# Reordering of the hand-over from the output projection through layer norm 1 to the first gate/up chunk: spare weight buffers, tile order, and per-token-tile transposes

A Trainium2 kernel in raw Bass, reviewed for correctness before it was run.

## The reference

~~~python
import jax
import jax.numpy as jnp
from jax import lax
import numpy as np
D_MODEL = 2048
BATCH = 1
SEQ = 512
DEPTH = 1
D_MIX = D_MODEL
W_POOL = D_MIX // 4
W_CONV = D_MIX // 4
W_DSA = D_MIX // 4
W_NSA = D_MIX - W_POOL - W_CONV - W_DSA
HEAD_DIM = 128
POOL_WINDOWS = (2, 4, 8, 16)
N_POOL_GROUPS = len(POOL_WINDOWS)
POOL_GROUP = W_POOL // N_POOL_GROUPS
CONV_WIDTH = 31
DSA_HEADS = W_DSA // HEAD_DIM
IDX_HEADS = 8
IDX_DIM = 64
DSA_TOPK_MAX = 256
NSA_HEADS = W_NSA // HEAD_DIM
NSA_CMP_BLOCK = 32
NSA_CMP_STRIDE = 16
NSA_SEL_BLOCK = 64
NSA_SEL_TOPK = 16
NSA_WINDOW = 512
Q_BLOCK = 128
D_FF = ((8 * D_MODEL + 3 * 256 - 1) // (3 * 256)) * 256
DN_ALPHA = (2 * DEPTH) ** 0.25
DN_BETA = (8 * DEPTH) ** -0.25
ATTN_SCALE = HEAD_DIM ** -0.5
IDX_SCALE = (IDX_HEADS * IDX_DIM) ** -0.5
IN_SIZES = (
    W_POOL,
    W_CONV, W_CONV,
    W_DSA, HEAD_DIM, HEAD_DIM,
    IDX_HEADS * IDX_DIM, IDX_DIM, IDX_HEADS,
    W_NSA,
    HEAD_DIM, HEAD_DIM,
    HEAD_DIM, HEAD_DIM,
    HEAD_DIM, HEAD_DIM,
    NSA_HEADS * 3,
)
IN_OFFSETS = tuple(int(v) for v in np.cumsum(IN_SIZES)[:-1])
D_IN = int(sum(IN_SIZES))
kernel_name = 'hybrid_pool_conv_dsa_nsa_deepnorm'
def _alibi_slopes():
    n = DSA_HEADS + NSA_HEADS
    s = np.power(2.0, -8.0 * np.arange(1, n + 1) / n).astype(np.float32)
    return jnp.asarray(s[0::2]), jnp.asarray(s[1::2])
def _layernorm(x, g, b, eps=1e-5):
    xf = x.astype(jnp.float32)
    mu = jnp.mean(xf, axis=-1, keepdims=True)
    var = jnp.mean(jnp.square(xf - mu), axis=-1, keepdims=True)
    y = (xf - mu) * lax.rsqrt(var + eps) * g.astype(jnp.float32) + b.astype(jnp.float32)
    return y.astype(x.dtype)
def _masked_softmax(s, mask):
    s = jnp.where(mask, s, -jnp.inf)
    m = jnp.max(s, axis=-1, keepdims=True)
    m = jnp.where(jnp.isfinite(m), m, 0.0)
    e = jnp.where(mask, jnp.exp(s - m), 0.0)
    return e / jnp.maximum(jnp.sum(e, axis=-1, keepdims=True), 1e-30)
def _sweep_blocks(fn, n_tokens):
    n_blocks = n_tokens // Q_BLOCK
    out = lax.map(fn, jnp.arange(n_blocks) * Q_BLOCK)
    out = jnp.moveaxis(out, 0, 1)
    return out.reshape((out.shape[0], n_blocks * Q_BLOCK) + out.shape[3:])
def _pool_mixer(u, w, scale):
    B, S, _ = u.shape
    ug = u.astype(jnp.float32).reshape(B, S, N_POOL_GROUPS, POOL_GROUP)
    cs = jnp.cumsum(ug, axis=1)
    pos = jnp.arange(S)
    outs = []
    for gi, win in enumerate(POOL_WINDOWS):
        c = cs[:, :, gi]
        prev = jnp.pad(c, ((0, 0), (win, 0), (0, 0)))[:, :S]
        cnt = jnp.minimum(pos + 1, win).astype(jnp.float32)[None, :, None]
        outs.append((c - prev) / cnt - ug[:, :, gi])
    d = jnp.stack(outs, axis=2)
    y = jnp.einsum('bsgc,gcd->bsgd', d, w.astype(jnp.float32)).reshape(B, S, W_POOL)
    return (y * scale.astype(jnp.float32)).astype(u.dtype)
def _conv_module(a, gate, conv_w, conv_b, ln_g, ln_b, pw_w, pw_b):
    h = a * jax.nn.sigmoid(gate)
    hp = jnp.pad(h, ((0, 0), (CONV_WIDTH - 1, 0), (0, 0)))
    h = lax.conv_general_dilated(hp, conv_w[:, None, :], window_strides=(1,), padding='VALID',
                                 dimension_numbers=('NWC', 'WIO', 'NWC'),
                                 feature_group_count=W_CONV) + conv_b
    h = jax.nn.silu(_layernorm(h, ln_g, ln_b))
    return h @ pw_w + pw_b
def _dsa_attention(q, k, v, iq, ik, iw, slopes):
    B, S, _ = q.shape
    q = q.reshape(B, S, DSA_HEADS, HEAD_DIM)
    iq = iq.reshape(B, S, IDX_HEADS, IDX_DIM)
    iw = iw.astype(jnp.float32) * IDX_SCALE
    topk = min(DSA_TOPK_MAX, S // 4)
    s_pos = jnp.arange(S)
    b_ix = jnp.arange(B)[:, None, None]
    def block(t0):
        t_pos = t0 + jnp.arange(Q_BLOCK)
        qb = lax.dynamic_slice_in_dim(q, t0, Q_BLOCK, axis=1)
        iqb = lax.dynamic_slice_in_dim(iq, t0, Q_BLOCK, axis=1)
        iwb = lax.dynamic_slice_in_dim(iw, t0, Q_BLOCK, axis=1)
        logits = jnp.einsum('bthd,bsd->bths', iqb, ik).astype(jnp.float32)
        score = jnp.einsum('bths,bth->bts', jax.nn.relu(logits), iwb)
        score = jnp.where(s_pos[None, None, :] <= t_pos[None, :, None], score, -jnp.inf)
        _, idx = lax.top_k(score, topk)
        kg = k[b_ix, idx]
        vg = v[b_ix, idx]
        dist = (t_pos[None, :, None] - idx).astype(jnp.float32)
        a = jnp.einsum('bthd,btjd->bhtj', qb, kg).astype(jnp.float32) * ATTN_SCALE
        a = a - slopes[None, :, None, None] * dist[:, None]
        p = _masked_softmax(a, (dist >= 0)[:, None])
        return jnp.einsum('bhtj,btjd->bthd', p.astype(vg.dtype), vg)
    return _sweep_blocks(block, S).reshape(B, S, W_DSA)
def _compress_blocks(raw, blk_idx, pos, w1, w2):
    B = raw.shape[0]
    blocks = raw[:, blk_idx] + pos
    h = jax.nn.gelu(blocks.reshape(B, blk_idx.shape[0], -1) @ w1)
    return h @ w2
def _nsa_attention(q, ck, cv, sk, sv, wk, wv, g, pos_k, pos_v, k_w1, k_w2, v_w1, v_w2, slopes):
    B, S, _ = q.shape
    q = q.reshape(B, S, NSA_HEADS, HEAD_DIM)
    t_all = jnp.arange(S)
    n_cmp = (S - NSA_CMP_BLOCK) // NSA_CMP_STRIDE + 1
    starts = np.arange(n_cmp) * NSA_CMP_STRIDE
    blk_idx = starts[:, None] + np.arange(NSA_CMP_BLOCK)[None, :]
    ends = blk_idx[:, -1]
    k_cmp = _compress_blocks(ck, blk_idx, pos_k, k_w1, k_w2)
    v_cmp = _compress_blocks(cv, blk_idx, pos_v, v_w1, v_w2)
    cd = (t_all[:, None] - ends[None, :]).astype(jnp.float32)
    a = jnp.einsum('bthd,bcd->bhtc', q, k_cmp).astype(jnp.float32) * ATTN_SCALE
    a = a - slopes[:, None, None] * cd
    p_cmp = _masked_softmax(a, cd >= 0)
    o_cmp = jnp.einsum('bhtc,bcd->bthd', p_cmp.astype(v_cmp.dtype), v_cmp)
    n_sel = S // NSA_SEL_BLOCK
    sel_start = np.arange(n_sel) * NSA_SEL_BLOCK
    overlap = ((starts[:, None] < sel_start[None, :] + NSA_SEL_BLOCK)
               & (ends[:, None] >= sel_start[None, :])).astype(np.float32)
    imp = jnp.einsum('bhtc,cn->btn', p_cmp, overlap)
    t_blk = t_all // NSA_SEL_BLOCK
    j = jnp.arange(n_sel)
    forced = (j[None, :] == 0) | (j[None, :] == t_blk[:, None]) | (j[None, :] == t_blk[:, None] - 1)
    imp = jnp.where(forced[None], jnp.inf, imp)
    imp = jnp.where((j[None, :] <= t_blk[:, None])[None], imp, -jnp.inf)
    n_top = min(NSA_SEL_TOPK, n_sel)
    _, sel_idx = lax.top_k(imp, n_top)
    ks_b = sk.reshape(B, n_sel, NSA_SEL_BLOCK, HEAD_DIM)
    vs_b = sv.reshape(B, n_sel, NSA_SEL_BLOCK, HEAD_DIM)
    wk_p = jnp.pad(wk, ((0, 0), (NSA_WINDOW, 0), (0, 0)))
    wv_p = jnp.pad(wv, ((0, 0), (NSA_WINDOW, 0), (0, 0)))
    b_ix = jnp.arange(B)[:, None, None]
    in_blk = jnp.arange(NSA_SEL_BLOCK)
    win_off = jnp.arange(Q_BLOCK + NSA_WINDOW) - NSA_WINDOW
    def block(t0):
        t_pos = t0 + jnp.arange(Q_BLOCK)
        qb = lax.dynamic_slice_in_dim(q, t0, Q_BLOCK, axis=1)
        idx = lax.dynamic_slice_in_dim(sel_idx, t0, Q_BLOCK, axis=1)
        kg = ks_b[b_ix, idx].reshape(B, Q_BLOCK, n_top * NSA_SEL_BLOCK, HEAD_DIM)
        vg = vs_b[b_ix, idx].reshape(B, Q_BLOCK, n_top * NSA_SEL_BLOCK, HEAD_DIM)
        kpos = (idx[..., None] * NSA_SEL_BLOCK + in_blk).reshape(B, Q_BLOCK, -1)
        sd = (t_pos[None, :, None] - kpos).astype(jnp.float32)
        a = jnp.einsum('bthd,btjd->bhtj', qb, kg).astype(jnp.float32) * ATTN_SCALE
        a = a - slopes[None, :, None, None] * sd[:, None]
        o_slc = jnp.einsum('bhtj,btjd->bthd', _masked_softmax(a, (sd >= 0)[:, None]).astype(vg.dtype), vg)
        kw_b = lax.dynamic_slice_in_dim(wk_p, t0, Q_BLOCK + NSA_WINDOW, axis=1)
        vw_b = lax.dynamic_slice_in_dim(wv_p, t0, Q_BLOCK + NSA_WINDOW, axis=1)
        wpos = t0 + win_off
        wd = (t_pos[:, None] - wpos[None, :]).astype(jnp.float32)
        wmask = (wd >= 0) & (wd < NSA_WINDOW) & (wpos[None, :] >= 0)
        a = jnp.einsum('bthd,bkd->bhtk', qb, kw_b).astype(jnp.float32) * ATTN_SCALE
        a = a - slopes[:, None, None] * wd
        o_win = jnp.einsum('bhtk,bkd->bthd', _masked_softmax(a, wmask).astype(vw_b.dtype), vw_b)
        return jnp.stack([o_slc, o_win], axis=2)
    o_sw = _sweep_blocks(block, S)
    gates = jax.nn.sigmoid(g.reshape(B, S, NSA_HEADS, 3))
    o = gates[..., 0:1] * o_cmp + gates[..., 1:2] * o_sw[:, :, 0] + gates[..., 2:3] * o_sw[:, :, 1]
    return o.reshape(B, S, W_NSA)
def setup_inputs(seed: int = 0) -> dict:
    key = jax.random.key(seed)
    ks = jax.random.split(key, 24)
    L = DEPTH
    def nrm(k, shape, scale):
        return jax.random.normal(k, shape, jnp.float32) * scale
    return {
        'x': nrm(ks[0], (BATCH, SEQ, D_MODEL), 1.0),
        'w_in': nrm(ks[1], (L, D_MODEL, D_IN), D_MODEL ** -0.5),
        'w_out': nrm(ks[2], (L, D_MIX, D_MODEL), D_MIX ** -0.5 * DN_BETA),
        'pool_w': nrm(ks[3], (L, N_POOL_GROUPS, POOL_GROUP, POOL_GROUP), POOL_GROUP ** -0.5),
        'pool_scale': 1.0 + nrm(ks[4], (L, W_POOL), 0.1),
        'conv_w': nrm(ks[5], (L, CONV_WIDTH, W_CONV), CONV_WIDTH ** -0.5),
        'conv_b': nrm(ks[6], (L, W_CONV), 0.02),
        'conv_ln_g': 1.0 + nrm(ks[7], (L, W_CONV), 0.05),
        'conv_ln_b': nrm(ks[8], (L, W_CONV), 0.02),
        'conv_pw_w': nrm(ks[9], (L, W_CONV, W_CONV), W_CONV ** -0.5),
        'conv_pw_b': nrm(ks[10], (L, W_CONV), 0.02),
        'cmp_pos_k': nrm(ks[11], (L, NSA_CMP_BLOCK, HEAD_DIM), 0.1),
        'cmp_pos_v': nrm(ks[12], (L, NSA_CMP_BLOCK, HEAD_DIM), 0.1),
        'cmp_k_w1': nrm(ks[13], (L, NSA_CMP_BLOCK * HEAD_DIM, HEAD_DIM), (NSA_CMP_BLOCK * HEAD_DIM) ** -0.5),
        'cmp_k_w2': nrm(ks[14], (L, HEAD_DIM, HEAD_DIM), HEAD_DIM ** -0.5),
        'cmp_v_w1': nrm(ks[15], (L, NSA_CMP_BLOCK * HEAD_DIM, HEAD_DIM), (NSA_CMP_BLOCK * HEAD_DIM) ** -0.5),
        'cmp_v_w2': nrm(ks[16], (L, HEAD_DIM, HEAD_DIM), HEAD_DIM ** -0.5),
        'ln1_g': 1.0 + nrm(ks[17], (L, D_MODEL), 0.05),
        'ln1_b': nrm(ks[18], (L, D_MODEL), 0.02),
        'ln2_g': 1.0 + nrm(ks[19], (L, D_MODEL), 0.05),
        'ln2_b': nrm(ks[20], (L, D_MODEL), 0.02),
        'w_gate_up': nrm(ks[21], (L, D_MODEL, 2 * D_FF), D_MODEL ** -0.5),
        'w_down': nrm(ks[22], (L, D_FF, D_MODEL), D_FF ** -0.5 * DN_BETA),
    }
def reference(x, w_in, w_out, pool_w, pool_scale, conv_w, conv_b, conv_ln_g, conv_ln_b,
              conv_pw_w, conv_pw_b, cmp_pos_k, cmp_pos_v, cmp_k_w1, cmp_k_w2, cmp_v_w1, cmp_v_w2,
              ln1_g, ln1_b, ln2_g, ln2_b, w_gate_up, w_down):
    slopes_dsa, slopes_nsa = _alibi_slopes()
    for l in range(DEPTH):
        (u_pool, c_a, c_g, d_q, d_k, d_v, i_q, i_k, i_w,
         n_q, n_ck, n_cv, n_sk, n_sv, n_wk, n_wv, n_g) = jnp.split(x @ w_in[l], IN_OFFSETS, axis=-1)
        y_pool = _pool_mixer(u_pool, pool_w[l], pool_scale[l])
        y_conv = _conv_module(c_a, c_g, conv_w[l], conv_b[l], conv_ln_g[l], conv_ln_b[l],
                              conv_pw_w[l], conv_pw_b[l])
        y_dsa = _dsa_attention(d_q, d_k, d_v, i_q, i_k, i_w, slopes_dsa)
        y_nsa = _nsa_attention(n_q, n_ck, n_cv, n_sk, n_sv, n_wk, n_wv, n_g,
                               cmp_pos_k[l], cmp_pos_v[l], cmp_k_w1[l], cmp_k_w2[l],
                               cmp_v_w1[l], cmp_v_w2[l], slopes_nsa)
        mix = jnp.concatenate([y_pool, y_conv, y_dsa, y_nsa], axis=-1)
        x = _layernorm(DN_ALPHA * x + mix @ w_out[l], ln1_g[l], ln1_b[l])
        gate, up = jnp.split(x @ w_gate_up[l], 2, axis=-1)
        x = _layernorm(DN_ALPHA * x + (jax.nn.silu(gate) * up) @ w_down[l], ln2_g[l], ln2_b[l])
    return x
_drawn_inputs = setup_inputs
def setup_inputs(seed=0):
    import zlib
    import numpy as np
    out = dict(_drawn_inputs(seed))
    spreads = {}
    factors = {'conv_b': 8.0,
     'conv_ln_g': 6.256,
     'conv_ln_b': 24.303,
     'conv_pw_b': 8.0,
     'cmp_pos_k': 8.0,
     'cmp_pos_v': 7.445,
     'cmp_k_w1': 4.116,
     'cmp_k_w2': 4.119,
     'ln1_b': 2.731,
     'ln2_b': 2.875,
     'pool_scale': 3.813}
    for name, (base, spread) in spreads.items():
        noise = np.random.default_rng([zlib.crc32(name.encode()), seed]).standard_normal(out[name].shape)
        drawn = base * np.exp(spread * noise) if base else spread * noise
        out[name] = jnp.asarray(drawn.astype(out[name].dtype))
    for name, factor in factors.items():
        out[name] = (out[name] * factor).astype(out[name].dtype)
    return out
~~~

## The kernel before

This version passed the check below.

Parts that the change does not touch are left out, as marked.

~~~python
from collections import namedtuple
from contextlib import ExitStack
import numpy as np
import concourse.bass as bass
from concourse import mybir
F32 = mybir.dt.float32
F32R = mybir.dt.float32r
ALU = mybir.AluOpType
ACT = mybir.ActivationFunctionType
AX = mybir.AxisListType
P = 128
SEQ = 512
D_MODEL = 2048
KT = D_MODEL // P
TT = SEQ // P
D_FF = 5632
HEADS = 4
IDX_HEADS, IDX_DIM = 8, 64
TOPK = min(256, SEQ // 4)
CONV_WIDTH = 31
CMP_BLOCK, CMP_STRIDE = 32, 16
N_CMP = (SEQ - CMP_BLOCK) // CMP_STRIDE + 1
ALPHA = 2.0 ** 0.25
LN_EPS = 1e-5
ATTN_SCALE = float(P) ** -0.5
IDX_SCALE = float(IDX_HEADS * IDX_DIM) ** -0.5
SLOPES_DSA = [2.0 ** -(2 * h + 1) for h in range(HEADS)]
SLOPES_NSA = [2.0 ** -(2 * h + 2) for h in range(HEADS)]
MASKED = -1e30
PICKED = -3e38
SLAB = 2048
C_POOL, C_A, C_G, C_DQ, C_IQ, C_IK, C_NQ, C_NG = 0, 512, 1024, 1536, 2304, 2816, 2888, 4168
W_IKW, W_NG = IDX_DIM + IDX_HEADS, 3 * HEADS
N_IDX, N_IKWG, N_CONV, N_POOL, N_QKV = 0, 4, 5, 13, 17
N_IN = 33
N_OUT = 16
FF_CHUNKS = D_FF // P
FF_GROUPS = FF_CHUNKS // 4
S_IQ, S_IKWG, S_CONV, S_SPARE, S_POOL, S_DQ, S_DK, S_DV, S_NQ = 0, 4, 5, 9, 10, 14, 18, 19, 20
S_CK, S_CV, S_SK, S_SV, S_WK, S_WV = 24, 25, 26, 27, 28, 29
N_SLOTS = 30
CONV_OUT = [S_SPARE, S_CONV, S_CONV + 1, S_CONV + 2]
CONV_BANKS = [2, 3, 4, 5]
VEC_ROWS = CONV_WIDTH + 5
V_CB, V_LG, V_LB, V_PB, V_PS = range(CONV_WIDTH, VEC_ROWS)
UNITS = [(S_DQ + h, S_DK, S_DV, SLOPES_DSA[h]) for h in range(HEADS)]
for _h in range(HEADS):
    UNITS += [(S_NQ + _h, S_SK, S_SV, SLOPES_NSA[_h]), (S_NQ + _h, S_WK, S_WV, SLOPES_NSA[_h])]
N_UNITS = len(UNITS)
N_TILES = N_UNITS * TT
SLAB_OF = {S_POOL + g: N_POOL + g for g in range(4)}
SLAB_OF.update({S_DQ + s: N_QKV + s for s in range(16)})
T_SLOTS = [S_IQ, S_IQ + 1, S_IQ + 2, S_IQ + 3, S_IKWG, S_CONV + 3, S_CONV, S_CONV + 1]
RING = len(T_SLOTS)
EARLY = 6
TURN_LAG = EARLY
WEIGH_LAG = TURN_LAG + 2
OUT_LAG = WEIGH_LAG + 1
LO_LAG = OUT_LAG + 1
X1_BANKS = [0, 1, 2, 3, 4, 5, 0, 1, 2, 3, 6, 7, 0, 1, 2, 3]
SEL_OFF = [None, 0, 2 * P, 5 * P]
MIX_ORDER = [0, 1, 4, 5, 6, 7, 2, 3] + list(range(8, 16))
MIX_BANKS = [4, 5, 6, 7, 4, 5, 6, 7]
GRAN = SLAB // 2
HALF_TOKS = SEQ // 2
CHUNK_AT = (0, 7, 14, 29)
DOWN_AT = 21
PER_GROUP = 36
S_ORDER = ("s1", "s2", "s4", "s3")
TAIL_SLOTS = ((0, 22), (2, 22), (4, 83), (5, 83), (1, 22), (3, 22), (0, 23), (2, 23))
# ... lines 71 to 79 left out
def build(nc, x, w_in, w_out, pool_w, pool_scale, conv_w, conv_b, conv_ln_g, conv_ln_b, conv_pw_w,
          conv_pw_b, cmp_pos_k, cmp_pos_v, cmp_k_w1, cmp_k_w2, cmp_v_w1, cmp_v_w2, ln1_g, ln1_b,
          ln2_g, ln2_b, w_gate_up, w_down, out):
    with ExitStack() as ctx:
        def sb(name, shape, dt=F32, where=ctx):
            return where.enter_context(nc.sbuf_tensor(name, shape, dt))
        def sem(name):
            return ctx.enter_context(nc.semaphore(name))
        psum = ctx.enter_context(nc.psum_tensor("psum", [P, 8, SEQ], F32))
# ... lines 89 to 149 left out
        h23 = sb("h23", [P, 2, 2, SEQ], F32R, feed)
        gains, biases = (ln1_gain, ln2_gain), (ln1_bias, ln2_bias)
        x_nat = proj[:, 0:16, :].rearrange("p (i k) s -> p i (k s)", i=TT)
        vec_nat = sel[0:VEC_ROWS, 0:SEQ]
        pos_nat = sel[0:2 * CMP_BLOCK, SEQ:SEQ + P]
        later = cmp_p[:, 0:P]
        ones = cmp_p[:, P:2 * P]
        ik_high = blk[64:128, 0, 0:SEQ]
        relu_ring = pt[:, :, :].rearrange("p a b -> p (a b)")[:, 0:6 * SEQ].rearrange("p (r s) -> p r s", r=6)
        squares = relu_ring
        rstd_conv = proj[:, S_CONV + 3, :]
        tmp_a, tmp_b = blk[:, 0, 0:SEQ], blk[:, 0, SEQ:2 * SEQ]
        cmp_pre = proj[0:N_CMP, S_IKWG, 0:2 * P]
        cmp_pT = blk[0:N_CMP, :, :].rearrange("c a b -> c (a b)").rearrange("c (h s) -> c h s", h=HEADS)
        flat_1, flat_2 = (t[:, :, :, :].rearrange("p k a n -> p (k a n)") for t in (xs_1, xs_2))
        spare_slot = (flat_1[:, 0:SLAB], flat_1[:, SLAB:2 * SLAB])
        late = [(flat[:, at:at + GRAN], flat[:, at + GRAN:at + 2 * GRAN])
                for flat in (flat_1, flat_2) for at in (0, 2 * GRAN)]
        raw_slot = [raw[:, i // 2, (i % 2) * GRAN:(i % 2 + 1) * GRAN] for i in range(4)] + \
            [raw_c[:, i, :] for i in range(2)]
        def ring_hi(at):
            r = (at + 2) % 4
            return w_hi[:, r // 2, (r % 2) * GRAN:(r % 2 + 1) * GRAN]
        def ring_lo(at):
            r = (at + 2) % 4
            return w_lo[:, r // 2, (r % 2) * GRAN:(r % 2 + 1) * GRAN]
        def h_part(j, part):
            return (h01, h23)[j // 2][:, part, j % 2, :]
        kh = KT // 2
        s_hi = {"s1": xs_1[:, :, 0, :], "s2": xs_2[:, :, 0, :], "s4": xs_4[:, :, 0, :],
                "s3": act_hi[:, 0:kh, HALF_TOKS:SEQ]}
# ... lines 181 to 308 left out
        N_AUX = 2
        FF0 = N_IN + N_OUT
        TILES0 = 8
        def copied(eng, n):
            eng.wait_ge(bank_free[n % 2], n // 2 + 1)
        def tile_ready(eng, group, slab, i):
            if i < TT - 1:
                eng.wait_ge(tile_done, group * (TT - 1) + (i + 1))
            else:
                eng.wait_ge(slab_done, slab + 1)
        block = ctx.enter_context(nc.Block())
        @block.sync
        def _(sp):
            def load(slot, src, shape_k):
                dst = raw[:, slot, 0:shape_k * (SLAB // shape_k)].rearrange("p (k n) -> p k n", k=shape_k)
                nc.sync.dma_start(dst, src).then_inc(raw_loaded[slot], 16)
            def x_tile(i):
                nc.sync.dma_start(x_nat[:, i, :], x_dram[:, i, :]).then_inc(x_loaded[i], 16)
# ... lines 327 to 343 left out
            for n in (2, 3):
                sp.wait_ge(split_done, n - 1)
                load(n % 2, win[:, :, C_IQ + n * P:C_IQ + (n + 1) * P], KT)
            sp.wait_ge(split_done, N_IKWG - 1)
            ikwg = raw[:, 0, 0:KT * (W_IKW + W_NG)].rearrange("p (k n) -> p k n", k=KT)
            nc.sync.dma_start(ikwg[:, :, 0:W_IKW], win[:, :, C_IK:C_IK + W_IKW]).then_inc(raw_loaded[0], 16)
            nc.sync.dma_start(ikwg[:, :, W_IKW:], win[:, :, C_NG:C_NG + W_NG]).then_inc(raw_loaded[0], 16)
            with sp.Fori(0, 4) as c:
                sp.wait_ge(split_done, 2 * c + (N_CONV - 1))
                load(1, win[:, :, bass.ds(c * P + C_G, P)], KT)
                sp.wait_ge(split_done, 2 * c + N_CONV)
                load(0, win[:, :, bass.ds(c * P + C_A, P)], KT)
            def pairs(count, first, column):
                with sp.Fori(0, count) as c:
                    sp.wait_ge(split_done, 2 * c + (first - 1))
                    load(1, win[:, :, bass.ds(c * (2 * P) + column, P)], KT)
                    sp.wait_ge(split_done, 2 * c + first)
                    load(0, win[:, :, bass.ds(c * (2 * P) + (column + P), P)], KT)
            pairs(2, N_POOL, C_POOL)
# ... lines 363 to 365 left out
            def aux_load(name, src, k):
                dst = aux_weights[name].rearrange("p (k n) -> p k n", k=k)
                nc.sync.dma_start(dst, src).then_inc(aux_loaded[name], 16)
            sp.wait_ge(logit_done, 3 * IDX_HEADS)
            aux_load("v0", wv1[:, 0:16, :], 16)
            for a in range(N_AUX):
                sp.wait_ge(split_done, N_IN - 1 + a)
                load((N_IN + a) % 2, wk1[:, 16 * a:16 * a + 16, :], 16)
            sp.wait_ge(var_done, 1)
            aux_load("pw", conv_pw_w[0].rearrange("(k p) n -> p k n", p=P), 4)
            aux_load("pool", pool_w[0].rearrange("g c d -> c g d"), 4)
            sp.wait_ge(aux_used, 1)
            aux_load("v1", wv1[:, 16:32, :], 16)
            for m in range(2):
                sp.wait_ge(aux_used, (4, 2)[m])
                load((m + 1) % 2, wout[:, 4 * m:4 * m + 4, 0:SEQ], 4)
            for m in range(2, 4):
                sp.wait_ge(split_done, N_IN + m - 1)
                load((m + 1) % 2, wout[:, 4 * m:4 * m + 4, 0:SEQ], 4)
            sp.wait_ge(mix_split, 16)
            nc.sync.dma_start(acc[:, :, :], x_dram).then_inc(resid_loaded, 16)
            nc.sync.dma_start(ln1_gain[:, :], ln1_g.to_broadcast([P, D_MODEL])).then_inc(ln_loaded, 16)
            nc.sync.dma_start(ln1_bias[:, :], ln1_b.to_broadcast([P, D_MODEL])).then_inc(ln_loaded, 16)
            with sp.Fori(1, 4) as n:
                for kq in range(4):
                    sp.wait_ge(split_done, 4 * n + (N_IN + kq - 1))
                    load((kq + 1) % 2, wout[:, 4 * kq:4 * kq + 4, bass.ds(n * SEQ, SEQ)], 4)
            def gate_up(first, chunk):
                for u in range(2):
                    sp.wait_ge(split_done, first + (u - 1))
                    load((u + 1) % 2, wgu[:, :, bass.ds(chunk * P + u * D_FF, P)], KT)
            gate_up(FF0, 0)
            sp.wait_ge(split_done, FF0 + 2)
            gate_up(FF0 + 2, 1)
            def block_load(slot, k_half, column):
                dst = raw_slot[slot].rearrange("p (k n) -> p k n", n=P)
                nc.sync.dma_start(dst, wgu[:, k_half * kh:(k_half + 1) * kh, column]).then_inc(block_loaded[slot], 16)
            def load_b11(col, par):
                block_load(2 + par, 0, bass.ds(col, P))
            def load_b12(col, par):
                block_load(par, 0, bass.ds(col + D_FF, P))
            def load_b22(col):
                block_load(4, 1, bass.ds(col + D_FF, P))
            def load_b21(col):
                block_load(5, 1, bass.ds(col, P))
            def load_down(slot, group, d):
                dst = raw_slot[slot].rearrange("p (k n) -> p k n", n=SEQ)
                n, half = d // 2, d % 2
                nc.sync.dma_start(dst, wdown[:, bass.ds(group * 4 + 2 * half, 2), n * SEQ:(n + 1) * SEQ])\
                    .then_inc(block_loaded[slot], 16)
            def released(ch, e):
                sp.wait_ge(lo_ready, ch.q + e + 1)
            def down_released(g, d):
                sp.wait_ge(lo_ready, g * PER_GROUP + (DOWN_AT + d + 1))
            load_b22(2 * P)
            load_b21(2 * P)
            sp.wait_ge(split_done, FF0 + 3)
            load_b11(2 * P, 0)
            load_b11(3 * P, 1)
            sp.wait_ge(split_done, FF0 + 4)
            load_b12(2 * P, 0)
            load_b12(3 * P, 1)
# ... lines 428 to 486 left out
            load_down(3, last, 5)
            sp.wait_ge(lo_ready, tail_q + 1)
            load_down(0, last, 6)
            sp.wait_ge(lo_ready, tail_q + 2)
            load_down(2, last, 7)
            sp.wait_ge(gran_done, c43.q + 4)
            nc.sync.dma_start(ln2_gain[:, :], ln2_g.to_broadcast([P, D_MODEL])).then_inc(ln_loaded, 16)
            nc.sync.dma_start(ln2_bias[:, :], ln2_b.to_broadcast([P, D_MODEL])).then_inc(ln_loaded, 16)
            def store(i, ready, blocks):
                sp.wait_ge(y_ready[i], ready)
                cols = slice(blocks[0] * SEQ, (blocks[-1] + 1) * SEQ)
                nc.sync.dma_start(out_dram[:, i, cols], acc[:, i, cols]).then_inc(stored, 16)
            stores = ((0, 1, (0, 1, 2, 3)), (1, 1, (0, 1, 2, 3)), (2, 1, (0, 1, 2, 3)), (3, 1, (0,)), (3, 2, (1,)),
                      (3, 3, (2,)), (3, 4, (3,)))
            for i, ready, blocks in stores:
                store(i, ready, blocks)
            sp.wait_ge(stored, 16 * len(stores))
        @block.gpsimd
        def _(pool):
            nc.gpsimd.memset(ident[:, :], 0.0).then_inc(const_ready, 1)
            pool.wait_ge(const_ready, 1)
            nc.gpsimd.affine_select(out=ident[:, :], in_=ident[:, :], compare_op=ALU.not_equal, fill=1.0,
                                    base=0, pattern=[[-1, P]], channel_multiplier=1).then_inc(ident_ready, 1)
            def split(slot, loads, n, words=SLAB, dst=None, used=-1):
                hi, lo = dst or (w_hi[:, slot, 0:words], w_lo[:, slot, 0:words])
                pool.wait_ge(raw_loaded[slot], loads)
                if used == -1 and not (isinstance(n, int) and n < 2):
                    used = n - 1
                if not (isinstance(used, int) and used <= 0):
                    pool.wait_ge(slab_done, used)
                nc.gpsimd.sem_inc(split_begun, 1)
                nc.gpsimd.tensor_scalar(hi, raw[:, slot, 0:words], 1.0, 1.0, ALU.mult, ALU.mult)\
                    .then_inc(hi_done, 1)
                pool.wait_ge(hi_done, n + 1)
                nc.gpsimd.tensor_tensor(lo, raw[:, slot, 0:words], hi.bitcast(F32), ALU.subtract)\
                    .then_inc(split_done, 1)
            for h in range(2):
                cols = slice(h * (SLAB // 2), (h + 1) * (SLAB // 2))
# ... lines 525 to 572 left out
            def split_piece(m, c):
                slot, cols = (m + 1) % 2, slice(c * SLAB // 4, (c + 1) * SLAB // 4)
                n_piece = 4 * m + c + 1
                if c == 0:
                    pool.wait_ge(raw_loaded[slot], (even, odd)[slot] + 16)
                    pool.wait_ge(slab_done, N_IN)
                nc.gpsimd.tensor_scalar(w_hi[:, slot, cols], raw[:, slot, cols], 1.0, 1.0,
                                        ALU.mult, ALU.mult).then_inc(piece_hi, 1)
# ... lines 581 to 584 left out
                    pool.wait_ge(piece_lo, n_piece)
                    nc.gpsimd.sem_inc(hi_done, 1)
                    nc.gpsimd.sem_inc(split_done, 1)
            pool.wait_ge(gates_ready, 1)
            for g in range(N_TILES):
                normalise(g)
                piece = g // TT - 2
                if g % TT == 0 and 0 <= piece < 8:
                    split_piece(piece // 4, piece % 4)
            def split_pairs(first, end):
                with pool.Fori(first, end) as c:
                    split(1, c * 16 + (odd + 16), 2 * c + N_IN)
                    split(0, c * 16 + (even + 16), 2 * c + (N_IN + 1))
            ff_pair = N_OUT // 2
            split_pairs(1, ff_pair - 1)
            split(1, odd + 16 * ff_pair, FF0 - 2)
            split(0, even + 16 * ff_pair, FF0 - 1, dst=spare_slot, used=0)
            split(0, even + 16 * (ff_pair + 1), FF0, used=FF0 - 2)
            split(1, odd + 16 * (ff_pair + 1), FF0 + 1, used=FF0)
            split(1, odd + 16 * (ff_pair + 2), FF0 + 2)
            split(0, even + 16 * (ff_pair + 2), FF0 + 3)
            first_tail = (FF_GROUPS - 1) * PER_GROUP + CHUNK_AT[1] + 7
            for piece in range(4):
                pool.wait_ge(hi_ready, first_tail + 2 * piece + 2)
                nc.gpsimd.tensor_tensor(late[piece][1], raw_slot[TAIL_SLOTS[4 + piece][0]],
                                        late[piece][0].bitcast(F32), ALU.subtract).then_inc(late_low, 1)
        @block.tensor
        def _(pe):
            def passes(out_ap, stat_hi, stat_lo, mov_hi, mov_lo, first, last):
                nc.tensor.matmul(out_ap, stat_hi, mov_hi, start=first, stop=False)
                nc.tensor.matmul(out_ap, stat_hi, mov_lo, start=False, stop=False)
                return nc.tensor.matmul(out_ap, stat_lo, mov_hi, start=False, stop=last)
            pe.wait_ge(ident_ready, 1)
            def turn_x(i):
# ... lines 619 to 627 left out
            def feature_slab(bank, slot, ready, m=P):
                pe.wait_ge(split_done, ready)
                for k in range(KT):
                    cols = slice(k * m, (k + 1) * m)
# ... lines 632 to 634 left out
            def proj_slab(n, m=P, free=None):
                parity = n % 2 if isinstance(n, int) else None
                if free is not None:
                    pe.wait_ge(bank_free[parity], free)
                feature_slab(parity, parity, n + 1, m).then_inc(slab_done, 1)
            def proj_pairs(first, count):
                with pe.Fori(0, count) as c:
                    for b in (1, 0):
                        pe.wait_ge(bank_free[b], c + ((first - 1) // 2 + (1 - b)))
                        feature_slab(b, b, 2 * c + (first + 2 - b)).then_inc(slab_done, 1)
            half_toks = SEQ // 2
            turn_x(0)
            turn_x(1)
            for half in range(2):
                pe.wait_ge(xt_lo, 8 * half + 8)
                toks = slice(half * half_toks, (half + 1) * half_toks)
                for k in range(KT):
# ... lines 652 to 656 left out
                    if half == 0 and k in (KT // 2 - 1, 3 * KT // 4 - 1):
                        turn_x(2 if k < KT // 2 else 3)
            mm.then_inc(slab_done, 1)
            proj_slab(1)
            proj_slab(2, free=1)
# ... lines 662 to 699 left out
            for a in range(4):
                kv = a // 2
                if a < N_AUX:
                    slot = (N_IN + a) % 2
                    pe.wait_ge(raw_loaded[slot], 16 * (N_IN // 2 + (1 if slot == 0 else 0) + 1))
                    weights = raw[:, slot, :]
                else:
# ... lines 707 to 785 left out
            def weigh(u):
# ... lines 787 to 800 left out
                mm.then_inc(pv_done, 1)
            def ring(slab):
                return w_hi[:, slab % 2, :], w_lo[:, slab % 2, :]
            def out_tile(n, part, i, slab):
                toks, out_ap = slice(i * P, (i + 1) * P), psum[:, 4 * (n % 2) + i, :]
                w_h, w_l = slab
# ... lines 807 to 813 left out
            for g in range(TURN_LAG, N_TILES + WEIGH_LAG):
                i = g - (N_TILES + WEIGH_LAG - TT)
                if i >= 0:
                    if i == 0:
                        nc.tensor.sem_inc(tile_added, TILES0)
                        pe.wait_ge(cmp_t_ready, HEADS)
                        pe.wait_ge(scored, N_TILES)
                        pe.wait_ge(split_done, N_IN + 1)
                    mm = out_tile(0, 0, i, ring(N_IN))
                    if i == TT - 1:
                        mm.then_inc(slab_done, 1)
                if EARLY <= g < N_TILES:
                    scores(g)
# ... lines 827 to 840 left out
                        mm.then_inc(cmp_t, 1)
            for n in range(3):
                for part in range(1 if n == 0 else 0, 4):
                    slab = N_IN + 4 * n + part
                    pe.wait_ge(split_done, slab + 1)
                    if n == 0:
                        pe.wait_ge(mix_split, (8, 8, 12, 16)[part])
                    for i in range(TT):
                        if part == 0 and n >= 2:
                            pe.wait_ge(tile_added, TILES0 + 4 * (n - 2) + i + 1)
                        mm = out_tile(n, part, i, ring(slab))
                        if i == TT - 1:
                            mm.then_inc(slab_done, 1)
                        elif part == 3:
                            mm.then_inc(tile_done, 1)
            for part in range(2):
                slab = N_IN + 12 + part
                pe.wait_ge(split_done, slab + 1)
                for i in range(TT):
                    if part == 0:
                        pe.wait_ge(tile_added, TILES0 + 4 + i + 1)
                    mm = out_tile(3, part, i, ring(slab))
                mm.then_inc(slab_done, 1)
            def turn_x1(i):
                pe.wait_ge(x1_ready[i], 1)
                for q in range(4):
                    e = 4 * i + q
                    if e >= 6:
                        pe.wait_ge(x1_lo, e - 5)
                    elif e >= 4:
                        pe.wait_ge(tile_added, TILES0 + 12 + (e - 4) + 1)
                    for k in range(4):
                        mm = nc.tensor.transpose(psum[:, X1_BANKS[e], k * P:(k + 1) * P],
                                                 acc[:, i, (4 * q + k) * P:(4 * q + k + 1) * P], ident[:, :])
                    mm.then_inc(x1_t, 1)
            pe.wait_ge(split_done, FF0 - 1)
            for i in range(TT):
                if i == TT - 1:
                    turn_x1(0)
                for part, slab in ((2, ring(FF0 - 2)), (3, spare_slot)):
                    if part == 3:
                        pe.wait_ge(split_done, FF0)
                        if i == TT - 1:
                            turn_x1(1)
                    mm = out_tile(3, part, i, slab)
                    if i == TT - 1:
                        mm.then_inc(slab_done, 1)
                    elif part == 3:
                        mm.then_inc(tile_done, 1)
            def turn_s(e):
                source = s_source[S_ORDER[e]]
                for t in range(2):
                    pe.wait_ge(s_natural, 2 * e + t + 1)
                    for q in range(2):
                        b = 2 * t + q
                        if e > 0:
                            pe.wait_ge(s_low, 4 * (e - 1) + b + 1)
                        for k in range(4):
                            mm = nc.tensor.transpose(psum[:, b, k * P:(k + 1) * P],
                                                     source[:, t, (4 * q + k) * P:(4 * q + k + 1) * P], ident[:, :])
                        mm.then_inc(s_t, 1)
            for half in range(2):
                pe.wait_ge(x1_lo, 8 * half + 8)
                toks = slice(half * half_toks, (half + 1) * half_toks)
                for v in range(2):
                    u = 1 - v if half == 0 else v
                    pe.wait_ge(split_done, FF0 + 1 + v)
                    for k in range(KT):
                        cols = slice(k * P, (k + 1) * P)
                        mm = passes(psum[:, 4 + u, toks], w_hi[:, 1 - u, cols], w_lo[:, 1 - u, cols],
                                    act_hi[:, k, toks], act_lo[:, k, toks], k == 0, k == KT - 1)
                        if half == 0 and v == 1 and k in (KT // 2 - 1, 3 * KT // 4 - 1):
                            turn_x1(2 if k < KT // 2 else 3)
                        if half == 1 and v == 1 and k == KT // 2 - 1:
                            turn_s(0)
                    if half == 1:
                        mm.then_inc(slab_done, 1)
            for u in range(2):
                pe.wait_ge(split_done, FF0 + 3 + u)
                for k in range(KT):
                    cols = slice(k * P, (k + 1) * P)
                    mm = passes(psum[:, 6 + u, :], w_hi[:, 1 - u, cols], w_lo[:, 1 - u, cols],
                                act_hi[:, k, :], act_lo[:, k, :], k == 0, k == KT - 1)
                    if (u, k) in ((0, 1), (0, 12), (1, 3)):
                        turn_s({(0, 1): 1, (0, 12): 2, (1, 3): 3}[u, k])
                mm.then_inc(slab_done, 1)
            pe.wait_ge(hid_ready, 1)
            nc.tensor.sem_inc(c11_done, 2)
            early, after = slice(0, HALF_TOKS), slice(HALF_TOKS, SEQ)
# ... lines 930 to 969 left out
            def down(g, pieces, ahead=0):
                for d in pieces:
# ... lines 972 to 975 left out
                    for i in range(TT):
                        if half == 0:
                            pe.wait_ge(tile_added, g * 16 + (4 * n + TILES0 + 12 + i + 1 + 16 * ahead))
                        for k in (2 * half, 2 * half + 1):
                            mm = down_products(i, k, i, ring_hi(DOWN_AT + d), ring_lo(DOWN_AT + d), k % 2)
# ... lines 981 to 1001 left out
            for e in range(16):
                i, n = e // 4, e % 4
                if e < 4:
                    pe.wait_ge(tile_added, added - 4 + e + 1)
                elif e >= 8:
                    pe.wait_ge(tile_added, added + e - 8 + 1)
                elif e == 4:
                    pe.wait_ge(c11_done, FF_CHUNKS)
# ... lines 1010 to 1025 left out
        def _(act):
# ... lines 1027 to 1032 left out
            def copy_out(n, slot, scale=1.0, rows=P):
                act.wait_ge(slab_done, n + 1)
                nc.scalar.activation(proj[0:rows, slot, :], psum[0:rows, n % 2, :], ACT.Copy,
                                     scale=scale).then_inc(bank_free[n % 2], 1)
            def conv_gate(c):
                n = N_CONV + 2 * c
                act.wait_ge(slab_done, n + 1)
                nc.scalar.activation(proj[:, S_CONV + c, :], psum[:, n % 2, :], ACT.Sigmoid)\
                    .then_inc(bank_free[n % 2], 1)
# ... lines 1042 to 1139 left out
            for g in range(TURN_LAG, N_TILES + OUT_LAG):
                if TURN_LAG <= g < N_TILES + TURN_LAG:
                    turned(g - TURN_LAG)
                if EARLY <= g < N_TILES:
                    exponentials(g)
                if g >= OUT_LAG and (g - OUT_LAG) % TT == TT - 1:
                    head_out((g - OUT_LAG) // TT)
            def deviation(i, half):
                act.wait_ge(var_ready, TT * half + i + 1)
                nc.scalar.activation(std[:, i:i + 1], moments[:, i, 1:2], ACT.Sqrt, bias=eps[:, :])\
                    .then_inc(std_done, 1)
            def x1_high(i):
                for q in range(4):
                    e = 4 * i + q
                    act.wait_ge(x1_t, e + 1)
                    nc.scalar.copy(act_hi[:, 4 * q:4 * q + 4, i * P:(i + 1) * P],
                                   psum[:, X1_BANKS[e], :].rearrange("p (k s) -> p k s", k=4)).then_inc(x1_hi, 1)
            deviation(0, 0)
            deviation(1, 0)
            x1_high(0)
            x1_high(1)
            deviation(2, 0)
            deviation(3, 0)
            x1_high(2)
            x1_high(3)
            def gate(j):
                act.wait_ge(slab_done, FF0 + 2 * j + 1)
                if j == 1:
                    act.wait_ge(hid_ready, 1)
                nc.scalar.activation(silu_g, psum[:, 4 + 2 * j, :], ACT.Silu).then_inc(silu_done, 1)
            def s_high_parts(e):
                for b in range(4):
                    t, q = b // 2, b % 2
                    act.wait_ge(s_t, 4 * e + b + 1)
                    nc.scalar.copy(s_hi[S_ORDER[e]][:, 4 * q:4 * q + 4, t * P:(t + 1) * P],
                                   psum[:, b, :].rearrange("p (k s) -> p k s", k=4)).then_inc(s_high, 1)
            def residual(i):
                nc.scalar.mul(acc[:, i, :], acc[:, i, :], ALPHA).then_inc(scaled, 1)
            def high(at, src):
                nc.scalar.copy(ring_hi(at), src).then_inc(hi_ready, 1)
# ... lines 1180 to 1266 left out
            residual(3)
            act.wait_ge(slab_done, FF0 + 4)
            chunk_high(c2, 2)
            chunk_high(c2, 3)
# ... lines 1271 to 1288 left out
        def _(ve):
# ... lines 1290 to 1308 left out
            def conv_value(c):
                n = N_CONV + 2 * c + 1
                copied(ve, n - 1)
                ve.wait_ge(slab_done, n + 1)
                nc.vector.tensor_tensor(proj[:, S_CONV + c, :], psum[:, n % 2, :], proj[:, S_CONV + c, :],
                                        ALU.mult).then_inc(bank_free[n % 2], 1)
# ... lines 1315 to 1496 left out
            for g in range(EARLY, N_TILES + LO_LAG):
# ... lines 1498 to 1507 left out
                if g == HEADS * TT:
                    for h in range(HEADS):
                        ve.wait_ge(cmp_t, h + 1)
                        nc.vector.tensor_copy(cmp_pT[:, h, :], psum[0:N_CMP, h % 2, :]).then_inc(cmp_t_ready, 1)
            def add_out(n, i):
                cols = acc[:, i, n * SEQ:(n + 1) * SEQ]
                tile_ready(ve, n, N_IN + 4 * n + 3, i)
                nc.vector.scalar_tensor_tensor(out=cols, in0=cols, scalar=ALPHA, in1=psum[:, 4 * (n % 2) + i, :],
                                               op0=ALU.mult, op1=ALU.add).then_inc(tile_added, 1)
                ve.wait_ge(tile_added, TILES0 + 4 * n + i + 1)
                link(nc.vector.bn_stats(stats[:, i, n, :], cols))
            def add_down(g, n, i):
# ... lines 1520 to 1522 left out
                else:
                    ve.wait_ge(gran_done, g * PER_GROUP + (DOWN_AT + 2 * n + 2))
                nc.vector.tensor_tensor(cols, cols, psum[:, i, :], ALU.add).then_inc(tile_added, 1)
            def add_tail(i, n, bank, tiles, count):
                cols = acc[:, i, n * SEQ:(n + 1) * SEQ]
                ve.wait_ge(tail_tile, tiles)
                nc.vector.tensor_tensor(cols, cols, psum[:, bank, :], ALU.add).then_inc(tile_added, 1)
                ve.wait_ge(tile_added, count)
                link(nc.vector.bn_stats(stats[:, i, n, :], cols))
            def moments_of(i):
                nc.vector.bn_aggr(moments[:, i, :], stats[:, i, :, :].rearrange("p n s -> p (n s)"))\
                    .then_inc(var_ready, 1)
            def rstd_of(i, half):
                ve.wait_ge(std_done, TT * half + i + 1)
                link(nc.vector.reciprocal(rstd[:, i:i + 1], std[:, i:i + 1]))
                nc.vector.scalar_tensor_tensor(out=shift[:, i:i + 1], in0=moments[:, i, 0:1], scalar=-1.0,
                                               in1=rstd[:, i:i + 1], op0=ALU.mult, op1=ALU.mult)\
                    .then_inc(rstd_ready, 1)
            def centre(i, cols, count, half):
                ve.wait_ge(var_ready, count)
                y = acc[:, i, cols]
                link(nc.vector.scalar_tensor_tensor(out=y, in0=y, scalar=moments[:, i, 0:1],
                                                    in1=gains[half][:, cols], op0=ALU.subtract, op1=ALU.mult))
            def scale_and_shift(i, cols, count, done, half):
                ve.wait_ge(rstd_ready, count)
                y = acc[:, i, cols]
                nc.vector.scalar_tensor_tensor(out=y, in0=y, scalar=rstd[:, i:i + 1], in1=biases[half][:, cols],
                                               op0=ALU.mult, op1=ALU.add).then_inc(done[i], 1)
            def x1_split(i):
                for q in range(4):
                    e = 4 * i + q
                    here = (slice(None), slice(4 * q, 4 * q + 4), slice(i * P, (i + 1) * P))
                    ve.wait_ge(x1_hi, e + 1)
                    nc.vector.tensor_tensor(act_lo[here],
                                            psum[:, X1_BANKS[e], :].rearrange("p (k s) -> p k s", k=4),
                                            act_hi[here].bitcast(F32), ALU.subtract).then_inc(x1_lo, 1)
            ve.wait_ge(resid_loaded, 16)
            for n in range(3):
                for i in range(TT):
                    add_out(n, i)
            ve.wait_ge(ln_loaded, 32)
            for i in range(2):
                add_out(3, i)
                moments_of(i)
                centre(i, slice(0, D_MODEL), i + 1, 0)
                rstd_of(i, 0)
                scale_and_shift(i, slice(0, D_MODEL), i + 1, x1_ready, 0)
            x1_split(0)
            add_out(3, 2)
            moments_of(2)
            x1_split(1)
            add_out(3, 3)
            moments_of(3)
            rstd_of(2, 0)
            rstd_of(3, 0)
            centre(2, slice(0, D_MODEL), 3, 0)
            scale_and_shift(2, slice(0, D_MODEL), 3, x1_ready, 0)
            centre(3, slice(0, D_MODEL), 4, 0)
            scale_and_shift(3, slice(0, D_MODEL), 4, x1_ready, 0)
            x1_split(2)
            x1_split(3)
            def combine(e, out_nat, in0, in1, op):
                for t in range(2):
                    nc.vector.tensor_tensor(out_nat[:, t, :], in0(t), in1(t), op).then_inc(s_natural, 1)
            def first_half(i):
                return acc[:, i, 0:GRAN]
            def second_half(i):
                return acc[:, i, GRAN:D_MODEL]
            def s_low_parts(e):
                name = S_ORDER[e]
                for b in range(4):
                    t, q = b // 2, b % 2
                    here = (slice(None), slice(4 * q, 4 * q + 4), slice(t * P, (t + 1) * P))
                    ve.wait_ge(s_high, 4 * e + b + 1)
                    nc.vector.tensor_tensor(s_lo_part[name][here], psum[:, b, :].rearrange("p (k s) -> p k s", k=4),
                                            s_hi[name][here].bitcast(F32), ALU.subtract).then_inc(s_low, 1)
# ... lines 1599 to 1680 left out
            combine(2, s_nat, second_half, lambda t: s2_nat[:, t, :], ALU.subtract)
            ve.wait_ge(slab_done, FF0 + 2)
            ve.wait_ge(silu_done, 1)
            nc.vector.tensor_tensor(hid, psum[:, 5, :], silu_g, ALU.mult).then_inc(hid_ready, 1)
# ... lines 1685 to 1692 left out
            chunk_low(c2, 1)
            ve.wait_ge(slab_done, FF0 + 4)
            ve.wait_ge(silu_done, 2)
            ve.wait_ge(hid_lo, 2)
# ... lines 1697 to 1731 left out
_INS = ["x", "w_in", "w_out", "pool_w", "pool_scale", "conv_w", "conv_b", "conv_ln_g", "conv_ln_b",
        "conv_pw_w", "conv_pw_b", "cmp_pos_k", "cmp_pos_v", "cmp_k_w1", "cmp_k_w2", "cmp_v_w1",
        "cmp_v_w2", "ln1_g", "ln1_b", "ln2_g", "ln2_b", "w_gate_up", "w_down"]
def kernel(**inputs):
# ... lines 1736 to 1739 left out
    for name in _INS:
        a = np.ascontiguousarray(inputs[name])
        arrays[f"in_{name}"] = a
        args.append(nc.dram_tensor(f"in_{name}", a.shape, mybir.dt.from_np(a.dtype), kind="ExternalInput").ap())
    out = nc.dram_tensor("out", (1, SEQ, D_MODEL), F32, kind="ExternalOutput").ap()
# ... lines 1745 to 1748 left out
~~~

## The change

The change overlaps the tail of the output projection with layer norm 1 and the transposes of x1. Two spare weight buffers in `xs_1` and `xs_2` hold the last two output slabs, so PE can finish the last column block one token tile at a time, and VectorE and ScalarE run a uniform per-tile pipeline (add, normalise, transpose, split). Ring slot 1 comes free earlier, so gate and up of chunk 0 are split in natural order and the extra load wait goes away.

~~~diff
--- before.py
+++ after.py
@@ -161,9 +161,9 @@
         tmp_a, tmp_b = blk[:, 0, 0:SEQ], blk[:, 0, SEQ:2 * SEQ]
         cmp_pre = proj[0:N_CMP, S_IKWG, 0:2 * P]
         cmp_pT = blk[0:N_CMP, :, :].rearrange("c a b -> c (a b)").rearrange("c (h s) -> c h s", h=HEADS)
         flat_1, flat_2 = (t[:, :, :, :].rearrange("p k a n -> p (k a n)") for t in (xs_1, xs_2))
-        spare_slot = (flat_1[:, 0:SLAB], flat_1[:, SLAB:2 * SLAB])
+        spare_1, spare_2 = ((flat[:, 0:SLAB], flat[:, SLAB:2 * SLAB]) for flat in (flat_1, flat_2))
         late = [(flat[:, at:at + GRAN], flat[:, at + GRAN:at + 2 * GRAN])
                 for flat in (flat_1, flat_2) for at in (0, 2 * GRAN)]
         raw_slot = [raw[:, i // 2, (i % 2) * GRAN:(i % 2 + 1) * GRAN] for i in range(4)] + \
             [raw_c[:, i, :] for i in range(2)]
@@ -394,9 +394,8 @@
                 for u in range(2):
                     sp.wait_ge(split_done, first + (u - 1))
                     load((u + 1) % 2, wgu[:, :, bass.ds(chunk * P + u * D_FF, P)], KT)
             gate_up(FF0, 0)
-            sp.wait_ge(split_done, FF0 + 2)
             gate_up(FF0 + 2, 1)
             def block_load(slot, k_half, column):
                 dst = raw_slot[slot].rearrange("p (k n) -> p k n", n=P)
                 nc.sync.dma_start(dst, wgu[:, k_half * kh:(k_half + 1) * kh, column]).then_inc(block_loaded[slot], 16)
@@ -596,12 +595,12 @@
                     split(1, c * 16 + (odd + 16), 2 * c + N_IN)
                     split(0, c * 16 + (even + 16), 2 * c + (N_IN + 1))
             ff_pair = N_OUT // 2
             split_pairs(1, ff_pair - 1)
-            split(1, odd + 16 * ff_pair, FF0 - 2)
-            split(0, even + 16 * ff_pair, FF0 - 1, dst=spare_slot, used=0)
-            split(0, even + 16 * (ff_pair + 1), FF0, used=FF0 - 2)
-            split(1, odd + 16 * (ff_pair + 1), FF0 + 1, used=FF0)
+            split(1, odd + 16 * ff_pair, FF0 - 2, dst=spare_1, used=0)
+            split(0, even + 16 * ff_pair, FF0 - 1, dst=spare_2, used=0)
+            split(1, odd + 16 * (ff_pair + 1), FF0, used=FF0 - 3)
+            split(0, even + 16 * (ff_pair + 1), FF0 + 1, used=FF0 - 2)
             split(1, odd + 16 * (ff_pair + 2), FF0 + 2)
             split(0, even + 16 * (ff_pair + 2), FF0 + 3)
             first_tail = (FF_GROUPS - 1) * PER_GROUP + CHUNK_AT[1] + 7
             for piece in range(4):
@@ -852,16 +851,13 @@
                         if i == TT - 1:
                             mm.then_inc(slab_done, 1)
                         elif part == 3:
                             mm.then_inc(tile_done, 1)
-            for part in range(2):
-                slab = N_IN + 12 + part
-                pe.wait_ge(split_done, slab + 1)
-                for i in range(TT):
-                    if part == 0:
-                        pe.wait_ge(tile_added, TILES0 + 4 + i + 1)
-                    mm = out_tile(3, part, i, ring(slab))
-                mm.then_inc(slab_done, 1)
+            pe.wait_ge(split_done, FF0 - 3)
+            for i in range(TT):
+                pe.wait_ge(tile_added, TILES0 + 4 + i + 1)
+                mm = out_tile(3, 0, i, ring(FF0 - 4))
+            mm.then_inc(slab_done, 1)
             def turn_x1(i):
                 pe.wait_ge(x1_ready[i], 1)
                 for q in range(4):
                     e = 4 * i + q
@@ -872,17 +868,13 @@
                     for k in range(4):
                         mm = nc.tensor.transpose(psum[:, X1_BANKS[e], k * P:(k + 1) * P],
                                                  acc[:, i, (4 * q + k) * P:(4 * q + k + 1) * P], ident[:, :])
                     mm.then_inc(x1_t, 1)
-            pe.wait_ge(split_done, FF0 - 1)
             for i in range(TT):
-                if i == TT - 1:
-                    turn_x1(0)
-                for part, slab in ((2, ring(FF0 - 2)), (3, spare_slot)):
-                    if part == 3:
-                        pe.wait_ge(split_done, FF0)
-                        if i == TT - 1:
-                            turn_x1(1)
+                if i >= 2:
+                    turn_x1(i - 2)
+                for part, slab in ((1, ring(FF0 - 3)), (2, spare_1), (3, spare_2)):
+                    pe.wait_ge(split_done, FF0 - 3 + part)
                     mm = out_tile(3, part, i, slab)
                     if i == TT - 1:
                         mm.then_inc(slab_done, 1)
                     elif part == 3:
@@ -901,18 +893,17 @@
                         mm.then_inc(s_t, 1)
             for half in range(2):
                 pe.wait_ge(x1_lo, 8 * half + 8)
                 toks = slice(half * half_toks, (half + 1) * half_toks)
-                for v in range(2):
-                    u = 1 - v if half == 0 else v
-                    pe.wait_ge(split_done, FF0 + 1 + v)
+                for u in range(2):
+                    pe.wait_ge(split_done, FF0 + 1 + u)
                     for k in range(KT):
                         cols = slice(k * P, (k + 1) * P)
                         mm = passes(psum[:, 4 + u, toks], w_hi[:, 1 - u, cols], w_lo[:, 1 - u, cols],
                                     act_hi[:, k, toks], act_lo[:, k, toks], k == 0, k == KT - 1)
-                        if half == 0 and v == 1 and k in (KT // 2 - 1, 3 * KT // 4 - 1):
-                            turn_x1(2 if k < KT // 2 else 3)
-                        if half == 1 and v == 1 and k == KT // 2 - 1:
+                        if half == 0 and (u, k) in ((0, 1), (1, KT // 2 - 1)):
+                            turn_x1(2 + u)
+                        if half == 1 and u == 1 and k == KT // 2 - 1:
                             turn_s(0)
                     if half == 1:
                         mm.then_inc(slab_done, 1)
             for u in range(2):
@@ -1154,15 +1145,12 @@
                     act.wait_ge(x1_t, e + 1)
                     nc.scalar.copy(act_hi[:, 4 * q:4 * q + 4, i * P:(i + 1) * P],
                                    psum[:, X1_BANKS[e], :].rearrange("p (k s) -> p k s", k=4)).then_inc(x1_hi, 1)
             deviation(0, 0)
-            deviation(1, 0)
-            x1_high(0)
-            x1_high(1)
-            deviation(2, 0)
-            deviation(3, 0)
-            x1_high(2)
-            x1_high(3)
+            for i in range(1, TT):
+                deviation(i, 0)
+                x1_high(i - 1)
+            x1_high(TT - 1)
             def gate(j):
                 act.wait_ge(slab_done, FF0 + 2 * j + 1)
                 if j == 1:
                     act.wait_ge(hid_ready, 1)
@@ -1560,28 +1548,17 @@
             for n in range(3):
                 for i in range(TT):
                     add_out(n, i)
             ve.wait_ge(ln_loaded, 32)
-            for i in range(2):
+            for i in range(TT):
                 add_out(3, i)
                 moments_of(i)
                 centre(i, slice(0, D_MODEL), i + 1, 0)
                 rstd_of(i, 0)
                 scale_and_shift(i, slice(0, D_MODEL), i + 1, x1_ready, 0)
-            x1_split(0)
-            add_out(3, 2)
-            moments_of(2)
-            x1_split(1)
-            add_out(3, 3)
-            moments_of(3)
-            rstd_of(2, 0)
-            rstd_of(3, 0)
-            centre(2, slice(0, D_MODEL), 3, 0)
-            scale_and_shift(2, slice(0, D_MODEL), 3, x1_ready, 0)
-            centre(3, slice(0, D_MODEL), 4, 0)
-            scale_and_shift(3, slice(0, D_MODEL), 4, x1_ready, 0)
-            x1_split(2)
-            x1_split(3)
+                if i > 0:
+                    x1_split(i - 1)
+            x1_split(TT - 1)
             def combine(e, out_nat, in0, in1, op):
                 for t in range(2):
                     nc.vector.tensor_tensor(out_nat[:, t, :], in0(t), in1(t), op).then_inc(s_natural, 1)
             def first_half(i):
~~~

## The check

The check is the build for the chip, then a run in the instruction-level simulator with its race detector on. The run must end, and the outputs must be finite and agree with the reference within bounds. The ways it can end:

A. it passes
B. a data race: two accesses to the same memory (SBUF, PSUM or DRAM) that nothing orders, a PSUM bank conflict among them
C. a semaphore race: a wait that different increments can meet, or an increment or clear that is not ordered with a wait and can change what the wait sees
D. deadlock or hang: instructions wait on each other for ever, whether the build finds the cycle, the simulator stops, or the run times out
E. NaN or inf turns up in an output or on the way
F. wrong values: finite, but they differ from the reference by more than the check allows
G. a read of memory that was never written or still holds another tile's data, or an access out of bounds
H. the build refuses the kernel: no space, an operand or instruction that the hardware rules do not allow, or a check of the builder such as low-precision accumulation
I. the chip stops the program with an error

## The review, before the run

**Weight slabs (FF0 = 49).**
- Split 46 is the last of `split_pairs`. Splits 47 and 48 go to `spare_1` and `spare_2`.
- Split 49 overwrites ring slot 1, last read by slab 45. `used=FF0 - 3` waits for slab_done 46, so slab 45 is done. Safe.
- Split 50 overwrites slot 0, last read by slab 46. It waits for 47. Safe.
- Splits 51 and 52 use the default waits of 50 and 51, and PE finishes slabs 49 and 50 in that order in half 1. Safe.
- PE waits `FF0 - 3 + part`, that is 47, 48 and 49 for slabs 46, 47 and 48. Correct.

**Raw loads.** Slot 1 is reloaded after split_done 50 (split 49 reads slot 1) and slot 0 after 51. With the new split order the deleted wait is redundant. The `raw_loaded` targets still match slot by slot.

**Counts.** slab_done gains one for slab 45 and three at `i == TT - 1`, giving 49. tile_done gains three. `add_out(3, i)` still finds both values it waits for.

**Spare buffers.** PE reads them before `turn_s`, and `s_t` orders the later writes to `xs_1` and `xs_2`. What shared their memory earlier is not visible. Pool has seen slab_done 45, so attention is over. An overlap of `xs_2` with `ln1_gain` or `ln1_bias` cannot be excluded from the shown lines.

**act_hi/act_lo.** `x1_high(i)` overwrites only token tile i's columns. `turn_x1(0)` and `turn_x1(1)` come after every product of tiles 0 and 1. Safe if `out_tile` reads only its own `toks`.

**Deadlock.** `turn_x1(1)` needs x1_lo 2. That needs `x1_high(0)`, which needs `deviation(1)`, and VectorE's trip 1 feeds `deviation(1)` before `x1_split(0)`. `add_out(3, 2)` needs only tile 2, issued before `turn_x1(1)`. No cycle.

**PSUM banks of the transposes: the least trusted place.**
- Output tiles (3, i) sit in banks 4 to 7. `X1_BANKS[8:12]` is 2, 3, 6, 7, so `turn_x1(2)` writes bank 7 at e = 11. Bank 7 holds tile (3, 3), which `add_out(3, 3)` reads.
- At e = 11 PE waits `x1_ready[2]` and `pe.wait_ge(x1_lo, e - 5)`, that is 6. The enclosing half 0 has already waited for x1_lo 8.
- Before the change, VectorE ran `add_out(3, 3)` ahead of `scale_and_shift(2, ..., x1_ready, 0)`, so `x1_ready[2]` covered bank 7.
- The new loop runs trip 2 as `add_out(3, 2)`, x1_ready[2], `x1_split(1)`. Only trip 3 then runs `add_out(3, 3)`. `x1_split(1)` brings x1_lo to 8, so every one of these waits is met before `add_out(3, 3)` is issued.
- PE's other wait there, split_done 50, comes from Pool, which waits on loads and slab_done 46 and on nothing from VectorE. The tile_added waits exist only for e = 4 and 5.
- So the transposes into bank 7 and VectorE's read of it are unordered. PE has six matmuls and twelve transposes to run first, so VectorE probably wins in time and the numbers may be right, but no semaphore enforces it. The Trainium skill's PSUM page says software must guard PSUM by bank and quadrant, since the hardware does not arbitrate.
- Bank 6 (e = 10) is safe: `add_out(3, 2)` precedes x1_ready[2].
- Banks 4 and 5 have tile_added waits, then x1_lo 8 before the gate/up products.
- `turn_x1(3)` reuses banks 0 to 3 under x1_lo 7 to 10, matching their previous readers.

**Numerics and shapes.** The spares are 2 × 2048 words in a 4096-word tensor, and the products and accumulation order per bank are unchanged.

Chances: A 8%, B 85%, C 1%, D 2%, E 1%, F 2%, G 0.5%, H 0.4%, I 0.1%.

Forecast: B

## The result

The version failed with a data race.

~~~text
PsumBankConflict: PSUM bank conflict (core 0): PE WRITE(psum) and the earlier DVE READ(psum) both use PSUM bank 7, partitions 0-31, and nothing orders them: the earlier instruction is DVE instruction #658 and engine PE is only synchronized with DVE instructions through #657. Two engines may not access one 2048-byte PSUM bank within the same 32-partition quadrant at the same time, reads included and whether or not their bytes overlap (here partitions 0-127 on DVE and 0-127 on PE): the bank is one single-ported RAM per partition and the hardware does not arbitrate. On trn2 the NEFF runs to completion and NRT reports TRAINIUM_NC_ERROR_TYPE_PSUM_COLLISION (NRT_EXEC_COMPLETED_WITH_ERR, code 1004), a colliding read can return corrupted data and a colliding Activation or DVE write is mostly dropped; measured for every pairing of a PE write, an Activation read or write and a DVE read or write in one block, clean across quadrants and across banks. Order the two with a semaphore wait, or put them on different banks. (neuron-cc's scheduler fences such pairs, in a pass concourse does not run; Tile serializes the accesses to each PSUM bank.)
Prior Instruction I-8290 : DVE TensorScalarPtr wait:S[slab_done]>=49 out=[dt.float32@acc_set+7680:[[8192, 128], [1, 512]]] in=[dt.float32@acc_set+7680:[[8192, 128], [1, 512]], 1.189207115002721, dt.float32@psum_set+3584:[[4096, 128], [1, 512]]] op0=AluOpType.mult reverse0=False op1=AluOpType.add reverse1=False apply_transpose=False is_tensor_scalar_addr=False is_scalar_tensor_tensor=True is_tensor_tensor_scan=False negate_second_output=False  update:S[tile_added]++1
Current Instruction I-3012 :  PE Matmult wait:S[x1_lo]>=6 out=[dt.float32@psum_set+3584:[[4096, 128], [1, 128]]] in=[dt.float32@ident_set:[[128, 128], [1, 128]], dt.float32@acc_set+5632:[[8192, 128], [1, 128]]] start_tensor_calc=True stop_tensor_calc=True is_transpose=True tile_size=(128, 128) tile_position=(0, 0) 
~~~

## The repair

A later version passed the same check. Against the failing version:

~~~diff
--- before.py
+++ after.py
@@ -855,19 +855,21 @@
             pe.wait_ge(split_done, FF0 - 3)
             for i in range(TT):
                 pe.wait_ge(tile_added, TILES0 + 4 + i + 1)
                 mm = out_tile(3, 0, i, ring(FF0 - 4))
             mm.then_inc(slab_done, 1)
             def turn_x1(i):
                 pe.wait_ge(x1_ready[i], 1)
                 for q in range(4):
                     e = 4 * i + q
-                    if e >= 6:
+                    if e in (10, 11):
+                        pe.wait_ge(tile_added, TILES0 + 12 + (e - 8) + 1)
+                    elif e >= 6:
                         pe.wait_ge(x1_lo, e - 5)
                     elif e >= 4:
                         pe.wait_ge(tile_added, TILES0 + 12 + (e - 4) + 1)
                     for k in range(4):
                         mm = nc.tensor.transpose(psum[:, X1_BANKS[e], k * P:(k + 1) * P],
                                                  acc[:, i, (4 * q + k) * P:(4 * q + k + 1) * P], ident[:, :])
                     mm.then_inc(x1_t, 1)
             for i in range(TT):
                 if i >= 2:
~~~

## Why

**What collided.** The tool names two accesses to bank 7.
- The DVE instruction writes `acc_set+7680`. A token tile of `acc` holds 2048 words, and 7680 = 3·2048 + 3·512, so this is `add_out(3, 3)`. It reads `psum_set+3584` = 7·512, which is bank 7. Its `wait:S[slab_done]>=49` is what `tile_ready` gives for i = 3: N_IN + 12 + 3 + 1 = 49.
- The PE instruction reads `acc_set+5632` = 2·2048 + 12·128. That is i = 2, q = 3, k = 0, so e = 11. `X1_BANKS[11]` is 7, and the wait `x1_lo>=6` is `e - 5`.

**Why nothing orders them.** PE reaches e = 11 after `pe.wait_ge(x1_lo, 8 * half + 8)` with value 8, the split waits, `pe.wait_ge(x1_ready[i], 1)` for i = 2, and x1_lo 6.

In the new VectorE loop, trip 2 runs `add_out(3, 2)`, raises x1_ready[2], then runs `x1_split(1)`, which brings x1_lo to 8. Trip 3 starts after that with `add_out(3, 3)`. All of PE's VectorE-derived waits can therefore be met one instruction too early. This fits the message: PE is synchronised through #657 and the read is #658.

The value `e - 5` protects the previous x1 occupant of a bank. That is right for banks 0 to 3: e = 12 reuses the bank of e = 6 and waits for 7. Banks 6 and 7 have no earlier x1 occupant. Their last users are output tiles (3, 2) and (3, 3), which VectorE releases through `tile_added`.

**Why the earlier version passed.** VectorE ran `add_out(3, 3)` before `scale_and_shift(2, slice(0, D_MODEL), 3, x1_ready, 0)`. The wait on x1_ready[2] therefore covered bank 7, although it names acc rather than the bank. Folding the tiles into `for i in range(TT):` removed that cover, and no line of `turn_x1` replaced it. Moving `turn_x1(2)` up to `(0, 1)` shortens the distance but does not remove an order, since the old place rested on the same x1_ready[2].

**The repair.** For e = 11, `pe.wait_ge(tile_added, TILES0 + 12 + (e - 8) + 1)` is 8 + 12 + 3 + 1 = 24. That is the increment `add_out(3, 3)` itself makes, so the read has completed before the transpose writes. This is a cure.

It adds no cycle. `add_out(3, 3)` needs slab_done 49, which PE issues before half 0. VectorE's preceding `x1_split(1)` needs `turn_x1(1)`, which PE issues before parts 1 to 3 of tile 3.

The e = 10 half of the branch waits for 23, from `add_out(3, 2)`. x1_ready[2] already implied that, so it states the owner but is not needed for order. Dropping the x1_lo wait for e = 10 and 11 loses nothing, because half 0 has already waited for 8.

The spare buffers, the new split order and the deleted load wait have nothing to do with the fault. The repair leaves them alone and the later version passes.

**Not settled.** No run shows whether the failing version's values would have been right. The tool lists the DVE read as the earlier access, so in that simulated order the read came first.

## On a chip

It could do harm: the Trainium skill's PSUM page says a TensorE write and a VectorE read in one bank and quadrant at the same time are not arbitrated, end with status 1004, and can give the reader wrong data. If the transposes got in first, `add_out(3, 3)` would add transposed x1 in place of its product, which follows from the code. Whether the two really meet in time on silicon is not shown; PE has six matmuls and twelve transposes to run first.

## The review in hindsight

The review was right, and named the bank, e = 11 and both instructions. The deciding step was to give each bank of `X1_BANKS` its previous user, and then to place `add_out(3, 3)` in VectorE's order against the increments PE waits for: "`x1_split(1)` brings x1_lo to 8, so every one of these waits is met before `add_out(3, 3)` is issued." Comparing that with the old order, where `add_out(3, 3)` preceded x1_ready[2], showed what the change had taken away.

In that sentence "these waits" are x1_ready[2] and the x1_lo waits of 6 and 8 named in the bullets before it. The split_done wait depends on Pool and may be met later; the review takes it up separately in its next sentence, noting that Pool there waits on nothing from VectorE.

It left open whether `spare_2` overlaps the gains or biases. The later version keeps that buffer and passes, so the doubt came to nothing under this check.

## What to carry to other kernels

When instructions on one engine are reordered, list the other engines' waits that covered more than the buffer they name, and check that each such cover still holds. For every PSUM bank, find its actual last user; a formula such as `e - 5` that is right for reuse within one phase says nothing about the first use after another phase. Check that a wait covers the last access, read or write, that each other engine makes to the bank, by bank and quadrant, because the hardware does not arbitrate.
